# A change to a kernel

A Trainium2 kernel in Tile. Each change is traced through the code before it is run; then its result is given, and at the end why.

## The inputs

From the reference program:

~~~python
D_MODEL = 1024
BATCH = 1
SEQ = 512
DEPTH = 2
HEAD_DIM = 64
FOX_HEADS = 6
DIFF_HEADS = 4
DIFF_QK_DIM = 32
DIFF_V_DIM = 64
DSA_HEADS = 6
DSA_KV_DIM = 64
IDX_HEADS = 4
IDX_DIM = 64
DSA_TOPK = 256
ROPE_THETA = 500000.0
ROPE_FRACTION = 4
Q_BLOCK = 128
NORM_EPS = 1e-6
FFN_HIDDEN = -(-8 * D_MODEL // (3 * 256)) * 256
MIX_WIDTH = FOX_HEADS * HEAD_DIM + DIFF_HEADS * DIFF_V_DIM + DSA_HEADS * HEAD_DIM
SPLIT_SIZES = (
    FOX_HEADS * HEAD_DIM,
    FOX_HEADS * HEAD_DIM,
    FOX_HEADS * HEAD_DIM,
    FOX_HEADS,
    DIFF_HEADS * 2 * DIFF_QK_DIM,
    DIFF_HEADS * 2 * DIFF_QK_DIM,
    DIFF_HEADS * DIFF_V_DIM,
    DSA_HEADS * HEAD_DIM,
    DSA_KV_DIM,
    DSA_KV_DIM,
    IDX_HEADS * IDX_DIM,
    IDX_DIM,
    IDX_HEADS,
)
IN_WIDTH = sum(SPLIT_SIZES)
DEPTH_2 = 1
CHUNK = 64
LEFT_CHUNKS = 8
BAND = LEFT_CHUNKS + 1
ATTN_HEADS = 8
D_ATTN = ATTN_HEADS * HEAD_DIM
MAX_REL = 256
REL_FUTURE = CHUNK - 1
N_REL = REL_FUTURE + MAX_REL + 1
N_BRANCH = 2
def setup_inputs(seed=0):
    out = dict(first_inputs(seed))
    for name, value in second_inputs(seed + 1).items():
        if name != "x":
            out[name + "_2"] = value
    return out
def setup_inputs(seed=0):
    import zlib
    import numpy as np
    out = dict(_drawn_inputs(seed))
    spreads = {}
    factors = {'fox_qn': 5.565,
     'fox_kn': 5.888,
     'diff_qn': 3.655,
     'diff_kn': 3.068,
     'diff_subln': 3.412,
     'dsa_qn': 8.0,
     'dsa_kn': 5.714,
     'mix_norm_gain_2': 3.372,
     'b_gate_2': 5.967,
     'q_gain_2': 8.0,
     'k_gain_2': 8.0,
     'rel_bias_2': 3.531,
     'ssm_lambda_re_2': 64.0,
     'ssm_lambda_im_2': 3.157,
     'ssm_b_re_2': 3.153,
     'ssm_b_im_2': 3.804,
     'ssm_c_re_2': 3.437,
     'ssm_c_im_2': 3.564,
     'b_glu_2': 26.963,
     'group_bias_2': 35.522,
     'expert_bias_2': 36.451,
     'ffn_norm_gain_2': 5.537}
    for name, (base, spread) in spreads.items():
        noise = np.random.default_rng([zlib.crc32(name.encode()), seed]).standard_normal(out[name].shape)
        drawn = base * np.exp(spread * noise) if base else spread * noise
        out[name] = __import__('jax').numpy.asarray(drawn.astype(out[name].dtype))
    for name, factor in factors.items():
        out[name] = (out[name] * factor).astype(out[name].dtype)
    return out
~~~

## The kernel

This version passes the check below. Parts that the changes do not touch are left out, as marked.

~~~python
import math
from contextlib import ExitStack
from itertools import cycle
import numpy as np
import concourse.bass as bass
import concourse.tile as tile
from concourse import mybir
from concourse._compat import with_exitstack
from concourse.masks import make_identity
F32 = mybir.dt.float32
F32R = mybir.dt.float32r
BF16 = mybir.dt.bfloat16
F16 = mybir.dt.float16
I32 = mybir.dt.int32
AF = mybir.ActivationFunctionType
ALU = mybir.AluOpType
AX = mybir.AxisListType
PSUM = bass.MemoryType.PSUM
DRAM = bass.MemoryType.DRAM
P = 128
S = 512
D = 1024
NT = S // P
KD = D // P
EPS = 1e-6
NEG = -1e30
PSCALE = 2.0 ** 15
FFN = 2816
DEPTH = 2
MASKED = -1e38
TAKEN = -3e38
ATT_BUFS = 3
PRE = 16
MORE = 3
FQ, FK, FV, FF = 0, 384, 768, 1152
DQ, DK, DV = 1158, 1414, 1670
SQ, SK, SV = 1926, 2310, 2374
IQ, IK, IW = 2438, 2694, 2758
class Net:
    def __init__(self, ctx, tc, a):
        self.ctx, self.tc, self.nc, self.a = ctx, tc, tc.nc, a
        pool = lambda name, **k: ctx.enter_context(tc.tile_pool(name=name, **k))
        self.const = pool("const", bufs=1)
        self.ring = pool("ring", bufs=3)
        self.hp = pool("hp", bufs=2)
        self.psa = pool("psa", bufs=4, space=PSUM)
        self.psb = pool("psb", bufs=4, space=PSUM)
        self.dram = pool("dram", bufs=1, space=DRAM)
        self.tiny = pool("tiny", bufs=4)
        self.low = self.nc.vector
        self.raws = self.lows = self.rings = None
        self.turn = 0
        self.constants()
    def acc(self):
        return self.psa.tile([P, 512], F32, tag="acc", name="acc")
    def sm(self):
        return self.psb.tile([P, 512], F32, tag="sm", name="sm")
    def constants(self):
        nc, c = self.nc, self.const
        self.ident = c.tile([P, P], F32, name="ident")
        make_identity(nc, self.ident)
        self.identb = c.tile([P, P], BF16, name="identb")
        nc.vector.tensor_copy(self.identb, self.ident)
        tri = c.tile([P, P], F32, name="tri")
        nc.gpsimd.memset(tri, 0.0)
        nc.gpsimd.affine_select(out=tri, in_=tri, compare_op=ALU.is_ge, fill=-NEG, base=0, pattern=[[-1, P]], channel_multiplier=1)
        self.trib = c.tile([P, P], BF16, name="trib")
        nc.vector.tensor_copy(self.trib, tri)
        self.upto = c.tile([P, S], F32, name="upto")
        nc.gpsimd.memset(self.upto, 1.0)
        nc.gpsimd.affine_select(out=self.upto, in_=self.upto, compare_op=ALU.is_ge, fill=0.0, base=0, pattern=[[1, S]], channel_multiplier=-1)
        self.nhalf = c.tile([P, 64], F32, name="nhalf")
        nc.vector.memset(self.nhalf, -0.5)
        self.rope = c.tile([P, NT, 24], F32, name="rope")
        nc.sync.dma_start(out=self.rope, in_=self.a["rope"].rearrange("(t p) c -> p t c", p=P))
    def rsqrt(self, out, in_, scale):
        n = in_.free_size()
        t = self.tiny.tile([P, n], F32, tag="rs", name="rs")
        self.nc.vector.tensor_scalar(t, in_, scale, EPS, op0=ALU.mult, op1=ALU.add)
        self.nc.gpsimd.tensor_tensor(out=out, in0=t, in1=self.nhalf[:, :n], op=ALU.pow)
    def bcast_row(self, pool, src, n, name, tag=None):
        t = pool.tile([P, n], F32, name=name, tag=tag or name)
        self.nc.sync.dma_start(out=t, in_=src.partition_broadcast(P))
        return t
    def unit(self, parts, a, b):
        nc, n = self.nc, a * b
        raw = (self.raws or self.ring).tile([P, n], F32, tag="raw", name="raw")
        rv = raw.rearrange("p (a b) -> p a b", a=a)
        for dst, src in parts:
            nc.sync.dma_start(out=dst(rv), in_=src)
        ring = next(self.rings) if self.rings else self.ring
        hi = ring.tile([P, n], F32R, tag="hi", name="hi")
        lo = ring.tile([P, n], F32R, tag="lo", name="lo")
        nc.scalar.copy(hi, raw)
        low = next(self.lows) if self.lows else self.low
        low.tensor_tensor(out=lo, in0=raw, in1=hi.bitcast(F32), op=ALU.subtract)
        return hi.rearrange("p (a b) -> p a b", a=a), lo.rearrange("p (a b) -> p a b", a=a)
    def rows(self, w, r0, nr, c0, nc_):
        a = nr // P
        src = w[r0:r0 + nr, c0:c0 + nc_].rearrange("(k p) n -> p k n", p=P)
        return self.unit([(lambda v: v, src)], a, nc_)
    def mm3(self, out, l, r, start, stop):
        nc = self.nc
        nc.tensor.matmul(out, l[0], r[0], start=start, stop=False)
        nc.tensor.matmul(out, l[0], r[1], start=False, stop=False)
        nc.tensor.matmul(out, l[1], r[0], start=False, stop=stop)
    def big(self):
        return self.hp.tile([P, NT, D], F32, tag="big", name="big", bufs=1)
    def new_T(self):
        hi = [self.hp.tile([P, 4, S], F32R, tag="Th", name="Th") for _ in range(2)]
        lo = [self.hp.tile([P, 4, S], F32R, tag="Tl", name="Tl") for _ in range(2)]
        return hi, lo
    @staticmethod
    def Tk(T, k, sl=slice(None)):
        return T[0][k // 4][:, k % 4, sl], T[1][k // 4][:, k % 4, sl]
    def put_T(self, T, src, tb, g):
        nc = self.nc
        ps = self.sm()
        for c in range(4):
            nc.tensor.transpose(ps[:, c * P:(c + 1) * P], src[:, (4 * g + c) * P:(4 * g + c + 1) * P], self.ident)
        pv = ps.rearrange("p (c t) -> p c t", c=4)
        t = slice(tb * P, (tb + 1) * P)
        nc.scalar.copy(T[0][g][:, :, t], pv)
        nc.vector.tensor_sub(T[1][g][:, :, t], pv, T[0][g][:, :, t].bitcast(F32))
    def norm_T(self, x, gain, keep=None):
# ... lines 126 to 129 left out
        T = self.new_T()
        for tb in range(NT):
            h = h2 = big[:, 1 + tb % 3, :]
            ss = self.tiny.tile([P, 1], F32, tag="ss", name="ss")
            nc.scalar.activation(h, x[tb], AF.Square, accum_out=ss)
            r = self.tiny.tile([P, 1], F32, tag="r", name="r")
# ... lines 136 to 142 left out
    def project(self, T, w, c0, n):
        acc = [self.acc() for _ in range(NT)]
        for k2 in range(KD // 2):
            hi, lo = self.rows(w, k2 * 256, 256, c0, n)
            for kk in range(2):
                k = 2 * k2 + kk
                for tb in range(NT):
                    self.mm3(acc[tb][:, :n], self.Tk(T, k, slice(tb * P, (tb + 1) * P)), (hi[:, kk, :], lo[:, kk, :]), k == 0, k == KD - 1)
        return acc
    def qk_norm(self, acc, c0, H, d, gB, dst, name):
        nc, n = self.nc, H * d
        ss = self.tiny.tile([P, NT * H], F32, tag=f"ss{H}", name="ssq", bufs=2)
        for tb in range(NT):
            src = acc[tb][:, c0:c0 + n].rearrange("p (h d) -> p h d", h=H)
            sq = self.tmp.tile([P, n], F32, tag="sq", name="sq")
            nc.scalar.activation(sq, acc[tb][:, c0:c0 + n], AF.Square)
            nc.vector.tensor_mul(dst[:, tb, :].rearrange("p (h d) -> p h d", h=H), src, gB[:, None, :].to_broadcast([P, H, d]))
            nc.vector.tensor_reduce(ss[:, tb * H:(tb + 1) * H], sq.rearrange("p (h d) -> p h d", h=H), axis=AX.X, op=ALU.add)
        r = self.vp.tile([P, NT, H], F32, name="r" + name)
        self.rsqrt(r.rearrange("p t h -> p (t h)"), ss, 1.0 / d)
        return r
    def rotate(self, v, H, half, c0):
# ... lines 165 to 169 left out
        t = [self.tmp.tile([P, NT * H * half], F32, tag=f"rt{i}", name=f"rt{i}", bufs=1).rearrange("p (t h d) -> p t h d", t=NT, h=H) for i in range(4)]
# ... lines 171 to 176 left out
    def stack_pair(self, src):
        nc = self.nc
        ps = self.sm()
# ... lines 180 to 182 left out
        for i in range(2):
            T = self.stk.tile([P, S], F32R, tag="q", name="q", bufs=4)
# ... lines 185 to 189 left out
    def stack_dup(self, v, r, dup, d, tag, lows=None):
        nc, n = self.nc, dup * d
        t = self.stk.tile([P, NT, n], F32, tag="dup", name="dup")
# ... lines 193 to 198 left out
        ps = self.sm()
        for tb in range(NT):
            nc.tensor.transpose(ps[:n, tb * P:(tb + 1) * P], t[:, tb, :], self.ident)
        T = self.stk.tile([P, S], F32R, tag=tag, name=tag)
        nc.scalar.copy(T[:n], ps[:n])
        if lows is None:
            T2 = self.stk.tile([P, S], F32R, tag=tag + "l", name=tag + "l")
# ... lines 206 to 210 left out
    def v_parts(self, acc, c0, H, name):
        nc = self.nc
        v1 = self.vp.tile([P, NT, H, 66], BF16, name=name + "1", tag=name + "1", bufs=1)
        v2 = self.vp.tile([P, NT, H, 64], BF16, name=name + "2", tag=name + "2", bufs=1)
        v3 = self.vp.tile([P, NT, H, 64], BF16, name=name + "3", tag=name + "3", bufs=1)
        nc.gpsimd.memset(v1[:, :, :, 64:66], 1.0)
        for tb in range(NT):
            src = acc[tb][:, c0:c0 + H * 64].rearrange("p (h d) -> p h d", h=H)
            nc.scalar.copy(v1[:, tb, :, 0:64], src)
            t = self.tmp.tile([P, H * 64], F32, tag="vt", name="vt").rearrange("p (h d) -> p h d", h=H)
# ... lines 221 to 224 left out
    def attend(self, O, passes, n_k, vs, vh, S_, mask=None, add=None):
        nc = self.nc
        for blocks in ((1, 0), (2,), (3,)):
# ... lines 228 to 230 left out
            for qb in blocks:
# ... lines 232 to 234 left out
                L = (qb + 1) * P
# ... lines 236 to 241 left out
            for qb in blocks:
                L = (qb + 1) * P
                src = sp[:, at[qb]:at[qb] + L]
                m = self.tiny.tile([P, 1], F32, tag="m", name="m", bufs=8)
# ... lines 246 to 248 left out
                else:
                    sa = self.att.tile([P, S], F32, tag="sa", name="sa")[:, :L]
                    nc.vector.tensor_tensor_reduce(out=sa, in0=src, in1=w, scale=1.0, scalar=3e38, op0=ALU.add, op1=ALU.min, accum_out=m)
                    src = sa
                p = ps[qb] = self.att.tile([P, S], F32, tag="p", name="p")[:, :L]
# ... lines 254 to 258 left out
            ph = self.att.tile([P, S], F16, tag="ph", name="ph")
            pl = self.att.tile([P, S], F16, tag="pl", name="pl")
# ... lines 261 to 274 left out
    def staged(n, prepare, body, finish):
        ready = prepare(0)
        for h in range(n):
            ahead = prepare(h + 1) if h + 1 < n else None
            body(h, ready)
            ready = ahead
            if h:
                finish(h - 1)
        finish(n - 1)
    def S_all(self):
        self.turn += 1
        return self.sm() if self.turn % 5 == 0 else self.acc()
    def new_O(self):
        return self.sm()[:, :NT * 66].rearrange("p (t d) -> p t d", t=NT)
    def put_o(self, O, dst, f=None):
        nc = self.nc
        r = self.tiny.tile([P, NT, 1], F32, tag="ri", name="ri")
        nc.vector.reciprocal(r, O[:, :, 64:65])
        if f is not None:
            nc.vector.tensor_scalar(r, r, f, None, op0=ALU.mult)
        nc.vector.tensor_mul(dst, O[:, :, 0:64], r.to_broadcast([P, NT, 64]))
    def log_sigmoid(self, z, n):
        nc = self.nc
        t = lambda i: self.tmp.tile([P, n], F32, tag=f"ls{i}", name=f"ls{i}", bufs=1)
# ... lines 299 to 313 left out
    def mixer(self, x, l):
        nc, a, tc = self.nc, self.a, self.tc
        with ExitStack() as st:
            pool = lambda n, b, **k: st.enter_context(tc.tile_pool(name=f"{n}{l}", bufs=b, **k))
            self.tmp, self.stk, self.vp = pool("tmp", 2), pool("stk", 2), pool("vp", 1)
            xd = a["x"][0] if l == 0 else self.spill_x(x, f"xd{l}")
            T = self.norm_T(x, a["attn_norm"][l])
            self.xs.close()
            self.low = nc.gpsimd
            with tc.tile_pool(name=f"att{l}", bufs=ATT_BUFS, side="right") as self.att:
                OT = self._mixer(T, l, a["w_in"][l])
# ... lines 325 to 327 left out
    def _mixer(self, T, l, w):
# ... lines 329 to 331 left out
        def gain(name, d, f=1.0):
            t = self.bcast_row(one, a[name][l], d, name)
            if f != 1.0:
                nc.vector.tensor_scalar(t, t, f, None, op0=ALU.mult)
            return t
# ... lines 337 to 341 left out
        lam = one.tile([P, 4], F32, name="lam")
        for i in range(2):
            u = self.bcast_row(one, a[f"diff_lq{i + 1}"][l], 32, f"lq{i}")
            v = self.bcast_row(one, a[f"diff_lk{i + 1}"][l], 32, f"lk{i}")
            t = one.tile([P, 32], F32, name=f"lqk{i}")
# ... lines 347 to 353 left out
        sqk = one.tile([P, NT, 7 * 64], F32, name="sqk")
        r_sk = self.qk_norm(acc, 0, 1, 64, g_sk, sqk[:, :, 384:448], "sk")
        sv = self.v_parts(acc, SV - SK, 1, "sv")
        ix = one.tile([P, NT, 5 * 64], F32, name="ix")
        iw = one.tile([P, NT, 4], F32, name="iw")
# ... lines 359 to 365 left out
        for qb in range(1, NT):
            work[qb] = one.tile([P, (qb + 1) * P], F32, name=f"work{qb}")
        for h in range(4):
# ... lines 369 to 371 left out
            for qb in range(1, NT):
                L = (qb + 1) * P
# ... lines 374 to 376 left out
                rl = self.att.tile([P, S], F32, tag="p", name="rl")[:, :L]
# ... lines 378 to 382 left out
        for qb in range(1, NT):
            L = (qb + 1) * P
            nc.gpsimd.affine_select(out=work[qb][:, L - P:L], in_=work[qb][:, L - P:L], compare_op=ALU.is_ge, fill=MASKED, base=0, pattern=[[-1, P]], channel_multiplier=1)
        def topk_rounds(n):
            for _ in range(n):
                for qb in range(1, NT):
                    m8 = self.tiny.tile([P, 8], F32, tag=f"m8{qb}", name="m8", bufs=2)
                    nc.vector.max(m8, work[qb])
                    nc.vector.match_replace(out=work[qb], in_to_replace=m8, in_values=work[qb], imm_value=TAKEN)
        acc = self.project(T, w, DQ, 512)
        dqk = one.tile([P, NT, 512], F32, name="dqk")
# ... lines 394 to 399 left out
        fqk = one.tile([P, NT, 768], F32, name="fqk")
        box = {}
        def scaled(dst, r):
            for tb in range(NT):
                v = dst[:, tb, :].rearrange("p (h d) -> p h d", d=64)
                nc.gpsimd.tensor_tensor(out=v, in0=v, in1=r[:, tb, :, None].to_broadcast([P, 6, 64]), op=ALU.mult)
        def fill_fq():
            acc = self.project(T, w, FQ, 384)
            r = self.qk_norm(acc, 0, 6, 64, g_fq, fqk[:, :, 0:384], "fq")
            scaled(fqk[:, :, 0:384], r)
        def fill_fk():
            acc = self.project(T, w, FK, 384)
            box["rk"] = self.qk_norm(acc, 0, 6, 64, g_fk, fqk[:, :, 384:768], "fk")
        def fill_fv():
            acc = self.project(T, w, FV, 390)
            box["v"] = self.v_parts(acc, 0, 6, "fv")
            z = one.tile([P, NT, 6], F32, name="z")
# ... lines 417 to 422 left out
            crow = one.tile([6, S], F32, name="crow")
            nc.scalar.copy(crow, cp[0:6, :])
            box["c"] = self.dram.tile([6, S], F32, name=f"cd{l}")
            nc.sync.dma_start(out=box["c"], in_=crow)
        def fill_sq():
            acc = self.project(T, w, SQ, 384)
            r = self.qk_norm(acc, 0, 6, 64, g_sq, sqk[:, :, 0:384], "sq")
            self.rotate(sqk.rearrange("p t (h d) -> p t h d", h=7), 7, 8, 0)
            scaled(sqk[:, :, 0:384], r)
        fill = [fill_fq, None, fill_fk, None, fill_fv, None, fill_sq, None]
        o = self.big()
        def out_T(c):
            ps = self.sm()
            for tb in range(NT):
                nc.tensor.transpose(ps[:, tb * P:(tb + 1) * P], o[:, tb, c * P:(c + 1) * P], self.ident)
            hi, lo = self.Tk(box["OT"], c)
            nc.scalar.copy(hi, ps)
            nc.vector.tensor_sub(lo, ps, hi.bitcast(F32))
        od = o[:, :, 384:640].rearrange("p t (h d) -> p t h d", h=4)
        def diff_prep(j):
            q = self.stack_dup(dqv[:, :, j, :], r_dq[:, :, j], 3, 32, "k", (64, 96))
            k = self.stack_dup(dqv[:, :, 8 + j, :], r_dk[:, :, j], 3, 32, "kl", (32, 64))
            return q, k
        def diff_body(j, qk):
            h = j // 2
            O = self.new_O()
# ... lines 449 to 451 left out
            else:
                t = self.tmp.tile([P, NT, 64], F32, tag="dt", name="dt")
# ... lines 454 to 459 left out
        ss = self.tiny.tile([P, NT * 4], F32, tag="ssd", name="ssd", bufs=1)
        for tb in range(NT):
            sq = self.tmp.tile([P, 256], F32, tag="dsq", name="dsq")
            nc.scalar.activation(sq, o[:, tb, 384:640], AF.Square)
            nc.vector.tensor_reduce(ss[:, tb * 4:(tb + 1) * 4], sq.rearrange("p (h d) -> p h d", h=4), axis=AX.X, op=ALU.add)
        r = self.tiny.tile([P, NT * 4], F32, tag="rd", name="rd", bufs=1)
# ... lines 466 to 472 left out
        for qb in range(1, NT):
            sel[qb] = one.tile([P, (qb + 1) * P], BF16, name=f"sel{qb}")
# ... lines 475 to 477 left out
        def prep(h):
# ... lines 479 to 488 left out
            cB = one.tile([P, S], F32, name="cB", tag="cB", bufs=2)
            nc.sync.dma_start(out=cB, in_=box["c"][h].partition_broadcast(P))
            return q, k, cB
        def body(h, ready):
            q, k, cB = ready
            O = self.new_O()
            passes = [(q, k[0]), (q, k[1])]
            if h < 6:
                self.attend(O, passes, P, box["v"], h, self.S_all, mask=self.trib, add=lambda qb: cB[:, 0:(qb + 1) * P])
                self.put_o(O, o[:, :, h * 64:(h + 1) * 64])
            else:
                self.attend(O, passes, P, sv, 0, self.S_all, add=lambda qb: sel[qb])
                self.put_o(O, o[:, :, 256 + h * 64:256 + (h + 1) * 64])
        def finish(h):
            if h == 0:
                out_T(3)
                out_T(4)
            if h % 2:
                out_T(h // 2 if h < 6 else 2 + h // 2)
        self.staged(12, prep, body, finish)
        return box["OT"]
    def out_add(self, x, T, w, order):
        nc = self.nc
        for half in range(2):
            acc = [self.acc() for _ in range(NT)]
            for i, k in enumerate(order):
                hi, lo = self.rows(w, k * P, P, half * 512, 512)
                for tb in range(NT):
                    self.mm3(acc[tb], self.Tk(T, k, slice(tb * P, (tb + 1) * P)), (hi[:, 0, :], lo[:, 0, :]), i == 0, i == len(order) - 1)
            for tb in range(NT):
                xs = x[tb][:, half * 512:(half + 1) * 512]
                nc.vector.tensor_add(xs, xs, acc[tb])
    def ffn(self, x, l, side=iter(())):
        nc, a = self.nc, self.a
        wg, wd = a["w_gate_up"][l], a["w_down"][l]
        T = self.norm_T(x, a["ffn_norm"][l])
        self.low = nc.vector
        with ExitStack() as st:
            hid = st.enter_context(self.tc.tile_pool(name=f"hid{l}", bufs=12))
            tmp = st.enter_context(self.tc.tile_pool(name=f"ft{l}", bufs=2))
            for c0, cn in ((0, 12), (12, 10)):
                hs = []
                for c in range(c0, c0 + cn):
                    pg = []
                    for off in (0, FFN):
                        hi, lo = self.rows(wg, 0, D, off + c * P, P)
                        ps = self.sm()
                        for k in range(KD):
                            xh, xl = self.Tk(T, k)
                            nc.tensor.matmul(ps, hi[:, k, :], xh, start=k == 0, stop=False)
                            nc.tensor.matmul(ps, hi[:, k, :], xl, start=False, stop=False)
                            nc.tensor.matmul(ps, lo[:, k, :], xh, start=False, stop=k == KD - 1)
                        pg.append(ps)
                    g = tmp.tile([P, S], F32, tag="g", name="g")
                    nc.scalar.activation(g, pg[0], AF.Silu)
                    nc.vector.tensor_mul(g, g, pg[1])
                    hh = hid.tile([P, S], F32R, tag="hh", name="hh")
                    hl = hid.tile([P, S], F32R, tag="hl", name="hl")
                    nc.scalar.copy(hh, g)
                    nc.vector.tensor_sub(hl, g, hh.bitcast(F32))
                    hs.append((hh, hl))
                    next(side, None)
                for half in range(2):
                    acc = [self.acc() for _ in range(NT)]
                    for j in range(0, cn, 2):
                        next(side, None)
                        hi, lo = self.rows(wd, (c0 + j) * P, 2 * P, half * 512, 512)
                        for jj in range(2):
                            hh, hl = hs[j + jj]
                            for tb in range(NT):
                                t = slice(tb * P, (tb + 1) * P)
                                self.mm3(acc[tb], (hh[:, t], hl[:, t]), (hi[:, jj, :], lo[:, jj, :]), j + jj == 0, j + jj == cn - 1)
                    for tb in range(NT):
                        xs = x[tb][:, half * 512:(half + 1) * 512]
                        nc.vector.tensor_add(xs, xs, acc[tb])
            for _ in side:
                pass
    def open_x(self, src):
        self.xs = ExitStack()
        xp = self.xs.enter_context(self.tc.tile_pool(name="xp", bufs=1, side="right"))
        x = [xp.tile([P, D], F32, name=f"x{tb}") for tb in range(NT)]
        for tb in range(NT):
            self.nc.sync.dma_start(out=x[tb], in_=src[tb * P:(tb + 1) * P, :])
        return x
    def store_x(self, x, dst):
        for tb in range(NT):
            self.nc.sync.dma_start(out=dst[tb * P:(tb + 1) * P, :], in_=x[tb])
    def spill_x(self, x, name):
        xd = self.dram.tile([S, D], F32, name=name)
        self.store_x(x, xd)
        return xd
def rope_constants():
    def tables(d):
        rot = d // 4
        inv = (np.float32(1.0) / (np.float32(500000.0) ** (np.arange(0, rot, 2, dtype=np.float32) / np.float32(rot)))).astype(np.float32)
        ang = np.arange(S, dtype=np.float32)[:, None] * inv[None, :]
        return np.cos(ang).astype(np.float32), np.sin(ang).astype(np.float32)
    c64, s64 = tables(64)
    c32, s32 = tables(32)
    return np.ascontiguousarray(np.concatenate([c64, s64, c32, s32], axis=1))
NS = 8
NG, GC, NP = 32, 16, 64
Q = 8
NJ = S // Q
REL = 639
def second(self, x):
    nc, a, tc = self.nc, self.a, self.tc
    w = a["w_in_2"][0]
    with ExitStack() as st:
        def pool(stack, name, bufs=1, side="left"):
            return stack.enter_context(tc.tile_pool(name=name, bufs=bufs, side=side))
        xd = self.spill_x(x, "xd2")
        T = self.norm_T(x, a["mix_norm_gain_2"][0])
        self.low = nc.gpsimd
        self.xs.close()
        right = st.enter_context(ExitStack())
        self.vp = qkv = pool(right, "qkv2", side="right")
        with ExitStack() as st2:
# ... lines 607 to 619 left out
            qt = qkv.tile([P, NT, 512], F32, name="qt2")
            kt = qkv.tile([P, NT, 512], F32, name="kt2")
# ... lines 622 to 630 left out
            rr = qkv.tile([8, REL], F32, name="rr", tag="bias", bufs=2)
# ... lines 632 to 635 left out
            rel = self.dram.tile([8, REL], F32, name="rel")
# ... lines 637 to 639 left out
        yS = [(ys.tile([P, S], F32R, name=f"ysh{i}"), ys.tile([P, S], F32R, name=f"ysl{i}")) for i in range(4)]
        bg = ys.tile([P, 16], F32, name="bg")
        with ExitStack() as st2:
            self.sp = pool(st2, "glu", side="right")
            bgt = self.sp.tile([16, P], F32, name="bgt")
# ... lines 645 to 650 left out
        yA = [(ya.tile([P, S], F32R, name=f"yah{i}"), ya.tile([P, S], F32R, name=f"yal{i}")) for i in range(4)]
        big = self.big()
        o = big[:, :, 0:512]
        part = [big[:, n, 512:1024] if n < 4 else ya.tile([P, S], F32, name=f"part{n}") for n in range(KD)]
        gp = pool(mid, "gate", 2)
        wb = a["w_branch_2"][0]
        def branch(br, n, Y, dst):
            hi, lo = self.rows(w, 0, D, 2048 + br * D + n * P, P)
            ps = self.acc()
            for k in range(KD):
                self.mm3w(ps, (hi[:, k, :], lo[:, k, :]), self.Tk(T, k), k == 0, k == KD - 1)
            g = gp.tile([P, S], F32, tag="g", name="g")
            nc.scalar.activation(g, ps, AF.Sigmoid, bias=bg[:, br * KD + n:br * KD + n + 1])
            hi, lo = self.rows(wb, br * 512, 512, n * P, P)
            ps = self.acc()
            for k in range(4):
                self.mm3w(ps, (hi[:, k, :], lo[:, k, :]), Y[k], k == 0, k == 3)
            nc.vector.tensor_mul(dst if dst is not None else g, g, ps)
            return g
        with ExitStack() as st2:
            self.stk = pool(st2, "stk2", 2, side="right")
            self.att = pool(st2, "att2", ATT_BUFS, side="right")
            pair = {}
            def prep(h):
                bias = qkv.tile([P, S], F32, name="bias", tag="bias", bufs=2)
                nc.sync.dma_start(out=bias, in_=bass.AP(tensor=rel.tensor, offset=rel.offset + h * REL, ap=[[1, P], [1, S]]))
                nc.gpsimd.memset(bias[0:64, 0:64], -NEG)
                if h % 2 == 0:
                    pair["q"] = self.stack_pair(lambda tb: qt[:, tb, h * 64:(h + 2) * 64])
                k = self.stack_dup(kt[:, :, h * 64:(h + 1) * 64], r_k[:, :, h], 2, 64, "k")
                return pair["q"][h % 2], k, bias
            def body(h, ready):
                q, k, bias = ready
                O = self.new_O()
                self.attend(O, [(q, k[0]), (q, k[1])], P, vs, h, self.sm if h < 3 else self.S_all, add=lambda qb: bias[:, 0:(qb + 1) * P][:, ::-1])
                self.put_o(O, o[:, :, h * 64:(h + 1) * 64])
                branch(1, h, yS, part[h])
            def finish(h):
                if h % 2:
                    c = h // 2
                    ps = self.sm()
                    for tb in range(NT):
                        nc.tensor.transpose(ps[:, tb * P:(tb + 1) * P], o[:, tb, c * P:(c + 1) * P], self.ident)
                    nc.scalar.copy(yA[c][0], ps)
                    nc.vector.tensor_sub(yA[c][1], ps, yA[c][0].bitcast(F32))
            self.staged(8, prep, body, finish)
        right.close()
        self.low = nc.vector
        x = self.open_x(xd)
        with ExitStack() as st2:
            mg = st2.enter_context(tc.tile_pool(name="merge", bufs=1, side="right"))
            M = [(mg.tile([P, S], F32R, name=f"mh{i}"), mg.tile([P, S], F32R, name=f"ml{i}")) for i in range(KD)]
            for n in range(KD):
                g = branch(0, n, yA, None)
                nc.vector.tensor_add(g, g, part[n])
                nc.scalar.copy(M[n][0], g)
                nc.vector.tensor_sub(M[n][1], g, M[n][0].bitcast(F32))
            mid.close()
            self.pre = self.ctx.enter_context(tc.tile_pool(name="pre", bufs=PRE))
            wo = a["w_out_2"][0]
            for half in range(2):
                acc = [self.acc() for _ in range(NT)]
                for k in range(0, KD, 2):
                    hi, lo = self.rows(wo, k * P, 2 * P, half * 512, 512)
                    for kk in range(2):
                        for tb in range(NT):
                            t = slice(tb * P, (tb + 1) * P)
                            mh, ml = M[k + kk]
                            self.mm3(acc[tb], (mh[:, t], ml[:, t]), (hi[:, kk, :], lo[:, kk, :]), k + kk == 0, k + kk == KD - 1)
                for tb in range(NT):
                    xs = x[tb][:, half * 512:(half + 1) * 512]
                    nc.vector.tensor_add(xs, xs, acc[tb])
    return x
def mm3w(self, out, w, r, start, stop):
    nc = self.nc
    nc.tensor.matmul(out, w[0], r[0], start=start, stop=False)
    nc.tensor.matmul(out, w[0], r[1], start=False, stop=False)
    nc.tensor.matmul(out, w[1], r[0], start=False, stop=stop)
Net.mm3w = mm3w
Net.second = second
WID = NS * (3 * P + 3 * NJ)
def ssm_prepare(self, sp):
    nc, a = self.nc, self.a
    E = nc.vector
    t = lambda sh, name, dt=F32, **k: sp.tile(sh, dt, name=name, **k)
    self.ssm_par = [self.dram.tile([P, WID], F32, name=f"par{i}") for i in range(NG // NS)]
    lamT = t([P, 2, NG], "lamT")
    for i, nm in enumerate(("ssm_lambda_re_2", "ssm_lambda_im_2")):
        ld = t([NG, NP], f"ld{i}")
        nc.sync.dma_start(out=ld, in_=a[nm][0])
        ps = self.sm()
        nc.tensor.transpose(ps[0:NP, 0:NG], ld, self.ident[0:NG, 0:NG])
        for h in range(2):
            nc.scalar.copy(lamT[64 * h:64 * h + 64, i, :], ps[0:NP, 0:NG])
    lre, lim = lamT[:, 0, :], lamT[:, 1, :]
    step = self.bcast_row(sp, a["ssm_log_step_2"][0], NG, "step")
    nc.scalar.activation(step, step, AF.Exp)
    tn = {}
    def T(name, n=NG):
        if name not in tn:
            tn[name] = t([P, n], "c_" + name)
        return tn[name]
# ... lines 753 to 757 left out
    ki, kf, h = sp.tile([P, NG], I32, name="c_ki"), T("kf"), T("h")
# ... lines 759 to 768 left out
    E.tensor_scalar(h, h, 0.5, None, op0=ALU.mult)
    h2, sn, cs = T("h2"), T("sn"), T("cs")
    E.tensor_mul(h2, h, h)
    def series(out, first, last):
        E.tensor_scalar(out, h2, (-1.0) ** (last // 2) / math.factorial(last), (-1.0) ** (last // 2 - 1) / math.factorial(last - 2), op0=ALU.mult, op1=ALU.add)
        for k in range(last - 4, first - 1, -2):
            E.tensor_mul(out, out, h2)
            E.tensor_scalar(out, out, (-1.0) ** (k // 2) / math.factorial(k), None, op0=ALU.add)
# ... lines 777 to 783 left out
    E.tensor_scalar(ui, ui, 2.0, None, op0=ALU.mult)
# ... lines 785 to 793 left out
    def cmul(outr, outi, ar, ai, br, bi, shape):
        v = [z[:, :int(np.prod(shape[1:]))] for z in (t1, t2)]
        if len(shape) == 3:
            v = [z.rearrange("p (a b) -> p a b", a=shape[1]) for z in v]
        E.tensor_mul(v[0], ar, br)
        E.tensor_mul(v[1], ai, bi)
        E.tensor_sub(outr, v[0], v[1])
        E.tensor_mul(v[0], ar, bi)
        E.tensor_mul(v[1], ai, br)
        E.tensor_add(outi, v[0], v[1])
# ... lines 804 to 810 left out
    A, B = t([P, NG, Q + 1], "A"), t([P, NG, Q + 1], "B")
# ... lines 812 to 832 left out
    R = T("R")
# ... lines 834 to 848 left out
    for hf in range(NG // NS):
# ... lines 850 to 855 left out
        for dst, nm in ((bre, "ssm_b_re_2"), (bim, "ssm_b_im_2")):
# ... lines 857 to 867 left out
        BK = t([P, NS, GC], "BK", tag="BK")
        E.tensor_copy(BK[0:64], B1[0:64])
        E.tensor_copy(BK[64:128], B2[64:128])
        E.tensor_scalar(B2, B2, nsgn, None, op0=ALU.mult)
        yield
        C1, C2 = t([P, NS, GC], "C1", tag="C1"), t([P, NS, GC], "C2", tag="C2")
        for nm, dst, sc in (("ssm_c_re_2", C1, sgn), ("ssm_c_im_2", C2, None)):
# ... lines 875 to 891 left out
        W = t(sh, "W", tag="wt2")
# ... lines 893 to 909 left out
        K = t([P, NS, P], "K", tag="K")
        nc.gpsimd.memset(K, 0.0)
        kb = t([GC, NS, P], "kb", tag="wt2")
# ... lines 913 to 942 left out
        E.tensor_scalar(ei, ei, sgn, None, op0=ALU.mult)
# ... lines 944 to 948 left out
def ssm(self, acc):
    nc, sp = self.nc, self.sp
    E = nc.vector
    um = sp.tile([P, NG, 4, GC], F32, name="um")
    for r in range(4):
        nc.scalar.copy(um[:, :, r, :], acc[r].rearrange("p (g c) -> p g c", g=NG))
    perm = sp.tile([P, P], F32, name="perm")
# ... lines 956 to 958 left out
    t = lambda sh, name, dt=F32, **k: sp.tile(sh, dt, name=name, bufs=2, **k)
    for hf in range(NG // NS):
# ... lines 961 to 965 left out
        U = t([P, NS, NJ], "U", tag="U")
# ... lines 967 to 973 left out
        X = t([P, NS, NJ], "X", tag="X")
        z = t([P, NS, NJ], "z", tag="z")
        for q in range(NS // 8):
            ps = self.sm()
            for i in range(8):
                g = 8 * q + i
                nc.tensor.matmul(ps[:, i * NJ:(i + 1) * NJ], W1[:, g, :], U[:, g, :], start=True, stop=True)
            nc.scalar.copy(X[:, 8 * q:8 * q + 8, :].rearrange("p g j -> p (g j)"), ps)
        for q in range(NS // 8):
            qs = slice(8 * q, 8 * q + 8)
            f = lambda v: v[:, qs, :].rearrange("p g j -> p (g j)")
            ps = self.sm()
            nc.tensor.matmul(ps, perm, f(X), start=True, stop=True)
            E.tensor_mul(f(z), ps, f(ei))
            E.tensor_mul(f(X), f(X), f(er))
            E.tensor_add(f(X), f(X), f(z))
        fl = lambda v: v.rearrange("p g j -> p (g j)")
        E.tensor_tensor_scan(fl(z), fl(Rt), fl(X), 0.0, op0=ALU.mult, op1=ALU.add)
        St = t([P, NS, NJ + 1], "St", tag="St")
        E.memset(St[:, :, 0:1], 0.0)
        for q in range(NS // 8):
            qs = slice(8 * q, 8 * q + 8)
            f = lambda v: v[:, qs, :].rearrange("p g j -> p (g j)")
            ps = self.sm()
            nc.tensor.matmul(ps, perm, f(z), start=True, stop=True)
# ... lines 999 to 1009 left out
def glu(self, zj, yS):
    nc, a, sp = self.nc, self.a, self.sp
    E = nc.vector
    t = lambda sh, name, dt=F32, **k: sp.tile(sh, dt, name=name, **k)
    Z = []
    for c in range(4):
        ps = self.sm()
        for q in range(Q):
            nc.tensor.transpose(ps[:, q * NJ:(q + 1) * NJ], zj[:, q, 8 * c:8 * c + 8, :].rearrange("p g c -> p (g c)"), self.ident[0:64, 0:64])
        zf = t([P, S], f"zf{c}")
        nc.scalar.copy(zf.rearrange("p (j q) -> p q j", q=Q), ps.rearrange("p (q j) -> p q j", q=Q))
        zh, zl = t([P, S], f"zh{c}", F32R), t([P, S], f"zl{c}", F32R)
        nc.scalar.copy(zh, zf)
        E.tensor_sub(zl, zf, zh.bitcast(F32))
        Z.append((zf, zh, zl))
    bgl = t([P, 4], "bgl")
    bgt = t([4, P], "bglt")
    nc.sync.dma_start(out=bgt, in_=a["b_glu_2"].rearrange("o (n p) -> (o n) p", p=P))
    ps = self.sm()
    nc.tensor.transpose(ps[:, 0:4], bgt, self.ident[0:4, 0:4])
    E.tensor_copy(bgl, ps[:, 0:4])
    acc = [self.acc() for _ in range(4)]
    for k in range(0, 4, 2):
        hi, lo = self.rows(a["w_glu_2"][0], k * P, 2 * P, 0, 512)
        for kk in range(2):
            for c in range(4):
                cs_ = slice(c * P, (c + 1) * P)
                self.mm3w(acc[c], (hi[:, kk, cs_], lo[:, kk, cs_]), Z[k + kk][1:], k + kk == 0, k + kk == 3)
    for c in range(4):
        g = t([P, S], "glu", tag="glu")
        nc.scalar.activation(g, acc[c], AF.Sigmoid, bias=bgl[:, c:c + 1])
        E.tensor_mul(g, g, Z[c][0])
        nc.scalar.copy(yS[c][0], g)
        E.tensor_sub(yS[c][1], g, yS[c][0].bitcast(F32))
NE, EG, DE = 16, 4, 256
OUT_OF_RANGE = 4096.0
def route(self, T, sp, wp):
    nc, a = self.nc, self.a
    E = nc.vector
    t = lambda sh, name, dt=F32, **k: sp.tile(sh, dt, name=name, **k)
    rw = wp.tile([P, KD, P], F32, name="rw")
    nc.gpsimd.memset(rw, 0.0)
    nc.sync.dma_start(out=rw[:, :, 0:4], in_=a["w_group_router_2"][0].rearrange("(k p) n -> p k n", p=P))
    nc.sync.dma_start(out=rw[:, :, 4:20], in_=a["w_expert_router_2"][0].rearrange("(k p) n -> p k n", p=P))
    rh, rl = wp.tile([P, KD, P], F32R, name="rh"), wp.tile([P, KD, P], F32R, name="rl")
    nc.scalar.copy(rh, rw)
    E.tensor_sub(rl, rw, rh.bitcast(F32))
    b0 = t([1, 20], "b0")
    nc.sync.dma_start(out=b0[:, 0:4], in_=a["group_bias_2"])
    nc.sync.dma_start(out=b0[:, 4:20], in_=a["expert_bias_2"])
    ps = self.sm()
    nc.tensor.transpose(ps[0:20, 0:1], b0, self.ident[0:1, 0:1])
    bias = t([20, 1], "rb")
    E.tensor_copy(bias, ps[0:20, 0:1])
    ps = self.acc()
    for k in range(KD):
        self.mm3w(ps, (rh[:, k, :], rl[:, k, :]), self.Tk(T, k), k == 0, k == KD - 1)
    lt = t([20, S], "lt")
    nc.scalar.activation(lt, ps[0:20], AF.Identity, bias=bias)
    ps = self.sm()
    for tb in range(NT):
        nc.tensor.transpose(ps[:, tb * 20:(tb + 1) * 20], lt[:, tb * P:(tb + 1) * P], self.ident[0:20, 0:20])
    lg = t([P, NT, 20], "lg")
# ... lines 1073 to 1079 left out
    def softmax(out, x):
        E.tensor_reduce(m, x, axis=AX.X, op=ALU.max)
        E.tensor_sub(out, x, m[:, :, None].to_broadcast(sh))
        nc.scalar.activation(out, out, AF.Exp)
        E.tensor_reduce(m, out, axis=AX.X, op=ALU.add)
        E.reciprocal(m, m)
        E.tensor_mul(out, out, m[:, :, None].to_broadcast(sh))
    def first_max(val, hot, x):
        E.tensor_reduce(val, x, axis=AX.X, op=ALU.max)
        E.tensor_tensor(out=d, in0=x, in1=val[:, :, None].to_broadcast(sh), op=ALU.is_equal)
        E.tensor_mul(d, d, order)
        E.tensor_reduce(m, d, axis=AX.X, op=ALU.max)
        E.tensor_tensor(out=hot, in0=d, in1=m[:, :, None].to_broadcast(sh), op=ALU.is_equal)
# ... lines 1093 to 1116 left out
    sh4 = [P, NT, 4, 4]
    gates, member = t([P, NT, NE], "gates"), t([P, NT, NE], "member")
    v4 = lambda x: x.rearrange("p t (g e) -> p t g e", g=4)
    E.tensor_mul(v4(gates), ge[:, :, None, :].to_broadcast(sh4), gh[:, :, :, None].to_broadcast(sh4))
    E.tensor_mul(v4(member), h1[:, :, None, :].to_broadcast(sh4), gh[:, :, :, None].to_broadcast(sh4))
    return gates, member
def moe(self, x, out):
    nc, a, tc = self.nc, self.a, self.tc
    E = nc.vector
    hd = self.dram.tile([S, D], F32, name="hd")
    T = self.norm_T(x, a["ffn_norm_gain_2"][0], keep=hd)
    self.store_x(x, out)
    with ExitStack() as st:
        pool = lambda n, b, **k: st.enter_context(tc.tile_pool(name=n, bufs=b, **k))
        sp, self.ep = pool("route", 1), pool("experts", 2)
        with tc.tile_pool(name="router", bufs=1, side="right") as wp:
            gates, member = route(self, T, sp, wp)
        self.xs.close()
        more = pool("more", MORE, side="right")
        self.rings = cycle((self.ring, more))
        T = self.new_T()
        big = self.big()
        self.raws, self.lows = self.pre, cycle((E, nc.gpsimd, E))
        self.xparts = cycle([[v[g][:, 2 * i:2 * i + 2].rearrange("p a (k t) -> p (a k) t", t=P) for v in T] for g in range(2) for i in range(2)])
        self.xes, self.ys = cycle([big[:, 0], big[:, 1]]), cycle([big[:, 2], big[:, 3]])
        t = lambda sh, name, dt=F32, **k: sp.tile(sh, dt, name=name, **k)
        mb = t([P, NT, NE], "mb", BF16)
        E.tensor_copy(mb, member)
        before = t([P, P], "before", BF16)
        ones = t([P, P], "ones", BF16)
# ... lines 1147 to 1149 left out
        ps = self.sm()
# ... lines 1151 to 1156 left out
        place = t([P, NT, NE], "place")
        E.tensor_scalar(place, member, OUT_OF_RANGE, -OUT_OF_RANGE, op0=ALU.mult, op1=ALU.add)
        E.tensor_add(place.rearrange("p t e -> p (t e)"), place.rearrange("p t e -> p (t e)"), ps[:, 0:NT * NE])
        most = t([P, 1], "most")
# ... lines 1161 to 1164 left out
        pi = t([P, 1], "pidx", I32)
        nc.gpsimd.iota(pi, pattern=[[0, 1]], base=0, channel_multiplier=1)
        E.tensor_copy(vals[:, :, :, 0], pi[:, 0:1, None].to_broadcast([P, NT, NE]))
        for b in range(NT):
            E.memset(vals[:, b, :, 1:2], float(b))
        E.memset(vals[:, :, :, 2:3], 1.0)
        rest = t([P, NT, NE], "rest")
        E.tensor_copy(vals[:, :, :, 3], gates)
        E.tensor_sub(rest, gates, vals[:, :, :, 3])
        E.tensor_copy(vals[:, :, :, 4], rest)
        E.tensor_sub(rest, rest, vals[:, :, :, 4])
        E.tensor_copy(vals[:, :, :, 5], rest)
        ii = t([P, P], "ii", I32)
        self.slot = t([P, P], "slot")
        nc.gpsimd.iota(ii, pattern=[[1, P]], base=0, channel_multiplier=0)
        E.tensor_copy(self.slot, ii)
        self.place, self.vals, self.hd = place, vals, hd
        lists = []
        for es in ((0, 1), (2, 3), (4, 5, 6, 7), (8, 9, 10, 11), (12, 13, 14, 15)):
            sl = slots(self, es, 0, sp, f"a{es[0]}")
            lists += [(sl, i) for i in range(len(es))]
        self.staged(NE, lambda e: expert_in(self, e, *lists[e]), lambda e, hid: expert_out(self, e, *lists[e], hid, out), lambda e: None)
        n = nc.values_load(mosti[0:1, 0:1], min_val=0, max_val=S)
        with tc.If(n > P):
            for e in range(NE):
                for k in range(1, NT):
                    sl = slots(self, [e], k, sp, "b")
                    expert_out(self, e, sl, 0, expert_in(self, e, sl, 0), out)
def slots(self, es, k, sp, tag):
    nc = self.nc
    E = nc.vector
    n = len(es)
    ps = self.sm()
    for i, e in enumerate(es):
        hot = self.ep.tile([P, NT, P], BF16, tag="hot", name="hot")
        pl = self.place
        if k:
            pl = self.ep.tile([P, NT, NE], F32, tag="pl", name="pl")
            E.tensor_scalar(pl, self.place, -float(k * P), None, op0=ALU.add)
        E.tensor_tensor(out=hot, in0=self.slot[:, None, :].to_broadcast([P, NT, P]), in1=pl[:, :, e, None].to_broadcast([P, NT, P]), op=ALU.is_equal)
        for b in range(NT):
            nc.tensor.matmul(ps[:, i * 6:(i + 1) * 6], hot[:, b, :], self.vals[:, b, e, :], start=b == 0, stop=b == NT - 1)
    v = sp.tile([P, n, 6], F32, name="sv" + tag, tag="sv" + tag)
    E.tensor_copy(v.rearrange("p n c -> p (n c)"), ps[:, 0:6 * n])
    tok = sp.tile([P, 2, n], F32, name="st" + tag, tag="st" + tag)
# ... lines 1210 to 1212 left out
    ti = sp.tile([P, 2, n], I32, name="si" + tag, tag="si" + tag)
    E.tensor_copy(ti, tok)
    g = sp.tile([P, n], F32, name="sg" + tag, tag="sg" + tag)
# ... lines 1216 to 1218 left out
def expert_in(self, e, sl, i):
    nc, a, ep = self.nc, self.a, self.ep
    E = nc.vector
    ti, g = sl
    xe = next(self.xes)
    nc.gpsimd.indirect_dma_start(out=xe, out_offset=None, in_=self.hd, in_offset=bass.IndirectOffsetOnAxis(ap=ti[:, 0, i:i + 1], axis=0))
    xh, xl = next(self.xparts)
    fl = lambda v: v.rearrange("p k t -> p (k t)")
    for q in range(2):
        ps = self.sm()
        for c in range(4):
            nc.tensor.transpose(ps[:, c * P:(c + 1) * P], xe[:, (4 * q + c) * P:(4 * q + c + 1) * P], self.ident)
        h, l = fl(xh[:, 4 * q:4 * q + 4]), fl(xl[:, 4 * q:4 * q + 4])
        nc.scalar.copy(h, ps)
        E.tensor_sub(l, ps, h.bitcast(F32))
    ps = self.acc()
    wg, wu = a["w_e_gate_2"][0, e], a["w_e_up_2"][0, e]
    for k2 in range(KD // 2):
        rows = slice(k2 * 256, k2 * 256 + 256)
        hi, lo = self.unit([(lambda v, j=j: v[:, :, j * DE:(j + 1) * DE], w[rows].rearrange("(k p) n -> p k n", p=P)) for j, w in enumerate((wg, wu))], 2, 2 * DE)
        for kk in range(2):
            k = 2 * k2 + kk
            self.mm3(ps, (xh[:, k], xl[:, k]), (hi[:, kk, :], lo[:, kk, :]), k == 0, k == KD - 1)
    s = ep.tile([P, DE], F32, tag="s", name="s")
    nc.scalar.activation(s, ps[:, 0:DE], AF.Silu)
    E.scalar_tensor_tensor(s, ps[:, DE:2 * DE], g[:, i:i + 1], s, op0=ALU.mult, op1=ALU.mult)
    ps = self.sm()
    for c in range(2):
        nc.tensor.transpose(ps[:, c * P:(c + 1) * P], s[:, c * P:(c + 1) * P], self.ident)
    hh, hl = ep.tile([P, 2, P], F32R, tag="hh", name="hh"), ep.tile([P, 2, P], F32R, tag="hl", name="hl")
    nc.scalar.copy(fl(hh), ps[:, 0:2 * P])
    E.tensor_sub(fl(hl), ps[:, 0:2 * P], fl(hh).bitcast(F32))
    return hh, hl
def expert_out(self, e, sl, i, hid, out):
    nc, a = self.nc, self.a
    E = nc.vector
# ... lines 1255 to 1259 left out
    for c in range(2):
        hi, lo = self.rows(wd, c * P, P, 0, D)
        for half in range(2):
            hs = slice(half * 512, half * 512 + 512)
            self.mm3(acc[half], (hh[:, c], hl[:, c]), (hi[:, 0, hs], lo[:, 0, hs]), c == 0, c == 1)
    nc.scalar.copy(y[:, 0:512], acc[0])
    E.tensor_copy(y[:, 512:1024], acc[1])
    nc.gpsimd.indirect_dma_start(out=out, out_offset=bass.IndirectOffsetOnAxis(ap=ti[:, 1, i:i + 1], axis=0), in_=y, in_offset=None, bounds_check=S - 1, oob_is_err=False, compute_op=ALU.add)
Net.moe = moe
_INS = ["x", "attn_norm", "w_in", "fox_fb", "fox_qn", "fox_kn", "diff_qn", "diff_kn", "diff_lq1", "diff_lk1", "diff_lq2", "diff_lk2",
        "diff_subln", "dsa_qn", "dsa_kn", "w_out", "ffn_norm", "w_gate_up", "w_down", "mix_norm_gain_2", "w_in_2", "b_gate_2", "q_gain_2",
        "k_gain_2", "rel_bias_2", "ssm_lambda_re_2", "ssm_lambda_im_2", "ssm_log_step_2", "ssm_b_re_2", "ssm_b_im_2", "ssm_c_re_2",
        "ssm_c_im_2", "ssm_d_2", "w_glu_2", "b_glu_2", "w_branch_2", "w_out_2", "ffn_norm_gain_2", "w_group_router_2", "group_bias_2",
        "w_expert_router_2", "expert_bias_2", "w_e_gate_2", "w_e_up_2", "w_e_down_2"]
@with_exitstack
def net_kernel(ctx, tc, a, out):
    n = Net(ctx, tc, a)
    x = n.open_x(a["x"][0])
    for l in range(DEPTH):
        x = n.mixer(x, l)
        if l < DEPTH - 1:
            n.ffn(x, l)
        else:
            with tc.tile_pool(name="prep", bufs=1) as sp:
                n.ffn(x, l, ssm_prepare(n, sp))
    x = n.second(x)
    n.moe(x, out)
def kernel(**inputs):
    import concourse.bacc as bacc
    from concourse.bass_utils import run_bass_kernel_spmd
    nc = bacc.Bacc("TRN2", target_bir_lowering=False, num_devices=1)
    given = {n: np.ascontiguousarray(inputs[n]) for n in _INS}
    given["rope"] = rope_constants()
    arrays, a = {}, {}
    for n, v in given.items():
        arrays[f"in_{n}_dram"] = v
        a[n] = nc.dram_tensor(f"in_{n}_dram", v.shape, mybir.dt.from_np(v.dtype), kind="ExternalInput").ap()
    out = nc.dram_tensor("out_0_dram", (1, S, D), F32, kind="ExternalOutput").ap()
    with tile.TileContext(nc, schedule_with_timeline_sim=True) as tc:
        net_kernel(tc, a, out[0])
    r = run_bass_kernel_spmd(nc, [arrays], core_ids=[0])
    return r.results[0]["out_0_dram"]
~~~

## The check

Each version is built for the chip and then run in the instruction-level simulator with its race detector on. The run must end, and the outputs must be finite and agree with the reference within bounds. A version can fail by a data race, a semaphore race, a deadlock, NaN or inf, wrong values, a read of memory that it has not written, or a refusal by the build. The simulator fills memory that was never written with NaN and refuses most reads of bytes that still belong to an earlier tile. Tile gives a tile its slot at its first write; tiles of one tag take their slots in the order in which the code first writes them, while other ready work may be reordered; a deadlock over slots is found when the kernel is built.

## Change 1, to the kernel above

~~~diff
--- before.py
+++ after.py
@@ -720,6 +720,8 @@
                 for tb in range(NT):
                     xs = x[tb][:, half * 512:(half + 1) * 512]
                     nc.vector.tensor_add(xs, xs, acc[tb])
+    self.more_ = ExitStack()
+    self.more = self.more_.enter_context(tc.tile_pool(name="more", bufs=MORE, side="right"))
     return x
 def mm3w(self, out, w, r, start, stop):
     nc = self.nc
@@ -1043,17 +1045,12 @@
         E.tensor_sub(yS[c][1], g, yS[c][0].bitcast(F32))
 NE, EG, DE = 16, 4, 256
 OUT_OF_RANGE = 4096.0
-def route(self, T, sp, wp):
+def route(self, T, sp):
     nc, a = self.nc, self.a
     E = nc.vector
     t = lambda sh, name, dt=F32, **k: sp.tile(sh, dt, name=name, **k)
-    rw = wp.tile([P, KD, P], F32, name="rw")
-    nc.gpsimd.memset(rw, 0.0)
-    nc.sync.dma_start(out=rw[:, :, 0:4], in_=a["w_group_router_2"][0].rearrange("(k p) n -> p k n", p=P))
-    nc.sync.dma_start(out=rw[:, :, 4:20], in_=a["w_expert_router_2"][0].rearrange("(k p) n -> p k n", p=P))
-    rh, rl = wp.tile([P, KD, P], F32R, name="rh"), wp.tile([P, KD, P], F32R, name="rl")
-    nc.scalar.copy(rh, rw)
-    E.tensor_sub(rl, rw, rh.bitcast(F32))
+    part = lambda i, n, nm: (lambda v: v[:, :, i:i + n], a[nm][0].rearrange("(k p) n -> p k n", p=P))
+    rh, rl = self.unit([part(0, 4, "w_group_router_2"), part(4, 16, "w_expert_router_2")], KD, 20)
     b0 = t([1, 20], "b0")
     nc.sync.dma_start(out=b0[:, 0:4], in_=a["group_bias_2"])
     nc.sync.dma_start(out=b0[:, 4:20], in_=a["expert_bias_2"])
@@ -1063,7 +1060,7 @@
     E.tensor_copy(bias, ps[0:20, 0:1])
     ps = self.acc()
     for k in range(KD):
-        self.mm3w(ps, (rh[:, k, :], rl[:, k, :]), self.Tk(T, k), k == 0, k == KD - 1)
+        self.mm3w(ps[0:20], (rh[:, k, :], rl[:, k, :]), self.Tk(T, k), k == 0, k == KD - 1)
     lt = t([20, S], "lt")
     nc.scalar.activation(lt, ps[0:20], AF.Identity, bias=bias)
     ps = self.sm()
@@ -1129,11 +1126,8 @@
     with ExitStack() as st:
         pool = lambda n, b, **k: st.enter_context(tc.tile_pool(name=n, bufs=b, **k))
         sp, self.ep = pool("route", 1), pool("experts", 2)
-        with tc.tile_pool(name="router", bufs=1, side="right") as wp:
-            gates, member = route(self, T, sp, wp)
-        self.xs.close()
-        more = pool("more", MORE, side="right")
-        self.rings = cycle((self.ring, more))
+        gates, member = route(self, T, sp)
+        self.rings = cycle((self.ring, self.more))
         T = self.new_T()
         big = self.big()
         self.raws, self.lows = self.pre, cycle((E, nc.gpsimd, E))
@@ -1284,6 +1278,8 @@
                 n.ffn(x, l, ssm_prepare(n, sp))
     x = n.second(x)
     n.moe(x, out)
+    n.more_.close()
+    n.xs.close()
 def kernel(**inputs):
     import concourse.bacc as bacc
     from concourse.bass_utils import run_bass_kernel_spmd
~~~

### Trace

1. The diff, in order.
   - `second`: opens pool `more` (MORE=3, right side) just before `return x`, above the still open `xp`.
   - `route`: drops `wp`, `rw`, its memset and the two tiles `rh`/`rl`. The router weights now come through `self.unit(..., KD, 20)`, in the ring tags `raw`, `hi`, `lo`.
   - `route`: the logits matmul writes `ps[0:20]` with a 20-column stationary operand.
   - `moe`: the `router` pool goes, `self.xs.close()` goes, and `self.rings` uses `self.more`.
   - `net_kernel`: closes `more_` and then `xs` after `n.moe`.

2. Does `unit` write all that it reads? `raw` is [128, 160], viewed as a=8, b=20. The two parts fill columns 0:4 and 4:20 for each of the 8 k. That is 4+16=20 columns, so `nc.scalar.copy(hi, raw)` reads no unwritten byte. The lambdas take `i` and `n` as arguments of `part`, so each has its own pair. The names `self.raws`, `self.lows` and `self.rings` are still `None`, because `moe` sets them after `route`. The ring tags are therefore used, and 640 bytes fit in slots of 4096.

3. Which engine computes `lo`? `self.low = nc.vector` was set in `second` after `right.close()`. Both inputs are SBUF tiles at partition 0, so there is no quadrant mismatch.

4. Is the matmul shape coherent? `rh[:, k, :]` is [128, 20], `self.Tk(T, k)` is [128, 512] and the output `ps[0:20]` is 20 partitions by 512 fp32, one bank. The later reads are `ps[0:20]` only, in the Identity activation. The first matmul has start=True at k=0 and the last has stop at k=7, which gives 24 matmuls in one group. On the flags, the Trainium skill's PSUM page says that clearing works per written quadrant, so quadrant 0 is cleared. Partitions 20 to 31 are not read. The same page names float32r matmuls among those that force col_grp, with clearing still by written quadrant. It states no minimum of 128 columns. Nothing printed refuses M=20, though the old zero padding to 128 leaves a small doubt.

5. Do pool lifetimes nest? The right side holds `xp`, then `merge` above it. The `with ExitStack() as st2` that holds `merge` has ended when `more` opens, and `st` has ended too. The order is then xp, more. At the end `more_` closes before `xs`, last in and first out. `pre` is on the left and belongs to `ctx`. Left pools `route` and `experts` close inside `moe`. The stacks are consistent.

6. Does keeping `x` alive change ordering? `self.store_x(x, out)` still reads `x` before the scatter-adds into `out`. The x tiles are not overwritten now, so this hazard shrinks. `more` is no longer laid over freed x space.

7. What does keeping `xp` cost in space? It is 4 tiles of 1024 fp32, 4 × 4096 = 16384 bytes per partition. In the old code it was gone before `more` opened. Now `more`, `xp`, `pre`, `route` and `experts` coexist. The skill's SBUF page gives 224 KiB less 16 KiB of descriptor scratch, 208 KiB = 212992 bytes. Sum in bytes per partition:
   - const: ident 512, identb 256, tri 512, trib 256, upto 2048, nhalf 256, rope 384: 4224.
   - ring: raw, hi, lo at 4096, 3 slots each: 36864.
   - hp: big 16384, Th 2 × 8192, Tl 2 × 8192: 49152.
   - pre: 16 × 4096: 65536. Its tiles are `raw` of 2·2·DE = 1024 fp32.
   - experts, 2 slots: hot 1024, pl 256, s 1024, hh 1024, hl 1024, total 4352 × 2: 8704.
   - more: hi and lo, 3 × 4096 each: 24576.
   - xp: 16384.
   
   The total is 205440, which leaves 7552 bytes for `route` and `tiny`.

8. `route` from printed lines, padded to 32 bytes: b0 96, rb 32, lt 2048, lg 320, gates 256, member 256, mb 128, before 256, ones 256, place 256, most 32, pidx 32, rest 256, ii 512, slot 512. That is 5248. `vals` has 4·16·6 elements, its allocation left out; the three-way split of the gates and the bf16 `hot` in the same matmul indicate bf16, 768 bytes. That makes 6016. The `slots` tags a0, a2, a4, a8, a12 and b take sv 64+64+96·3+32 = 448, and st, si, sg 32 × 6 each = 576. The sum is 7040. The softmax scratch, `order` and `mosti` are left out and only add.

9. `tiny`, 4 slots unless said: rs 128 × 4 = 512 (NT·H = 32 for eight heads, by the shapes; that `second` call is left out), ss 128, r 128, ri 128, m 8 × 32 = 256, m8 three tags × 2 × 32 = 192, ssd 64, rd 64. The `ss6` and `ss1` tags, 2 slots each, take 192 and 64; `ss8` would take 256. This gives 1984, of which about 1344 is certain even if rs is only 96 wide and `ss8` is dropped.

10. Comparison. With 7040 and 1984 the total is 205440 + 9024 = 214464, above 212992 by 1472 bytes before left-out tiles. With the low `tiny` figure it is 213824, still 832 over. The old code at the same point lacked `xp`: 198080 plus left-out tiles, which fits. The old sum at the end of `second` checks the method: const, ring, hp, tiny, pre, xp and merge (16 × 2048 = 32768) come to 206912, also under the limit. The old route phase had xp plus a 12288-byte `router` pool but no `more`; it fits as well.

11. Could released pools relieve it? `prep`, `hid`, `ft`, `merge`, `gate` and the `right` pools are closed and are not counted. `pre` closes only with `ctx`, and `xp` only after `n.moe`. Nothing counted is closed before `route` and `experts` are in use.

12. Weighing. Data flow, ordering and the pool stack hold; the M=20 float32r matmul keeps only a slight doubt. The one fault found is space: 16384 bytes of `xp` stay reserved beside `more`, and the sum passes 208 KiB by one to three KiB. The margin is small, and it rests on the skill's approximate usable size and a few left-out tiles, all of which add. The forecast is that the build finds no room for the last pools of `moe`, before anything is simulated.

Verdict before the run: the build refuses it (chance of passing: 12 in 100).

### Result

The version was refused by the build.

~~~text
ValueError: Not enough space for pool "experts" with 8.5 kb per partition, max_allocated=0 in MemoryType.SB. There was 5.90625 kb per partition left
  Pool allocated at kernel.py:1127
  line 1295, in kernel: net_kernel(tc, a, out[0])
~~~

## Trying a fix

Step 10 found it: beside the retained `xp`, pool `experts` needs 8.5 kb and finds 5.90625, a shortage of 2656 bytes. A repair must free that much. `PRE = 15` frees 4096 bytes, keeping the early `more` and the open `xp`.

~~~diff
--- before.py
+++ after.py
@@ -31,5 +31,5 @@
 TAKEN = -3e38
 ATT_BUFS = 3
-PRE = 16
+PRE = 15
 MORE = 3
 FQ, FK, FV, FF = 0, 384, 768, 1152
~~~

One `pre` slot less raises the room from 5.90625 to 9.90625 kb, so `experts` fits with 1.40625 kb over, and no pool is opened after it. A `raw` tile still frees its slot after its copy and subtraction, so 15 slots rotate as 16 did. What remains is that the refusal hid every later stage: the 20-column float32r matmul and the race detector have not yet been tried. Chance of passing: 84 in 100.

The patched version passed the check.

The run confirms that `experts` fits with `PRE = 15`, and that the 20-column matmul, hidden by the refusal, passes in the simulator; the patched version was not run on a chip. The patch cures the fault: bytes are freed and no check is loosened. It gives up one `pre` slot, so one weight load fewer can be held ahead.

## Why change 1 failed

The deciding rule is the message's: a pool must fit in what the pools still open leave. Before the change `self.xs.close()` stood before `more` was opened, and `router` had closed too. The right side in `moe` then peaked at `xp` with `router`, 28672 bytes; now `xp` with `more` takes 40960, which is 12288 more.

On a chip. The build refuses this version, so no program exists and nothing reaches a chip.

The trace in hindsight. The forecast was right, and by the real cause. Step 7 and the first sum of step 10 decided it.

Step 9 is false in "about 1344 is certain": 1984 less 128 for the narrower rs and less 256 for `ss8` is 1600. Step 10 carries it on in "still 832 over": 205440 + 7040 + 1600 is 214080, which is 1088 over. The message shows a shortage of 2656 bytes; on a limit of about 212,800 the tiles left out or guessed come to about 1,000 beyond the 9024 counted.

The width of rs, the `ss8` tag and the size of `vals` rested on left-out lines. The patched version passed with the 20-column matmul, which closes the doubt of step 4 for the simulator.

To carry over. When a change opens a pool earlier or closes one later, add up in bytes every pool open together at each pool opening from the moved one on, including pools the old order had closed by then, and compare the sum with the usable size per partition.
